# A change to a kernel

A Trainium2 kernel in raw Bass. Each change is traced through the code before it is run; then its result is given, and at the end why.

## The inputs

From the reference program:

~~~python
D_MODEL = 1024
BATCH = 1
SEQ = 256
DEPTH = 2
MEM_LEN = 256
D_FF = 2816
LN_EPS = 1e-5
RMS_EPS = 1e-6
ROPE_THETA = 10000.0
DEEPNORM_ALPHA = (2 * DEPTH) ** 0.25
DEEPNORM_BETA = (8 * DEPTH) ** -0.25
Q_BLOCK = 128
NEG_INF = -1e30
N_BRANCHES = 4
GMLP_CHUNK = 128
GMLP_GROUPS = 4
GMLP_WIDTH = 512
GMLP_GROUP_DIM = GMLP_WIDTH // GMLP_GROUPS
CONV_WIDTH = 512
CONV_K = 3
MLA_HEADS = 8
MLA_Q_RANK = 256
MLA_KV_RANK = 128
MLA_NOPE = 64
MLA_ROPE = 32
MLA_V = 64
NSA_HEADS = 8
NSA_KV_GROUPS = 2
NSA_HPG = NSA_HEADS // NSA_KV_GROUPS
NSA_DIM = 64
NSA_KV_WIDTH = NSA_KV_GROUPS * NSA_DIM
CMP_BLOCK = 32
CMP_STRIDE = 16
SLC_BLOCK = 64
SLC_TOPK = 8
WINDOW = 512
XATTN_HEADS = 4
XATTN_DIM = 128
IN_SPLITS = (GMLP_WIDTH, GMLP_WIDTH,
             CONV_WIDTH, CONV_WIDTH, CONV_WIDTH,
             MLA_Q_RANK, MLA_KV_RANK, MLA_ROPE,
             NSA_HEADS * NSA_DIM) + (NSA_KV_WIDTH,) * 6 + (NSA_HEADS * 3,) + (D_MODEL,) * N_BRANCHES
IN_WIDTH = sum(IN_SPLITS)
def setup_inputs(seed=0):
    out = dict(first_inputs(seed))
    for name, value in second_inputs(seed + 1).items():
        if name != "x":
            out[name + "_2"] = value
    return out
def setup_inputs(seed=0):
    import zlib
    import numpy as np
    out = dict(_drawn_inputs(seed))
    spreads = {}
    factors = {'b_in': 5.232,
     'gmlp_ln_g': 8.0,
     'gmlp_ln_b': 8.0,
     'gmlp_bs': 8.0,
     'mla_qnorm_g': 8.0,
     'mla_kvnorm_g': 8.0,
     'nsa_pe_k': 25.384,
     'nsa_pe_v': 8.0,
     'ple_norm_2': 14.339,
     'gla_gate_bias_2': 3.507,
     'gla_head_norm_2': 3.908,
     'lru_conv_b_2': 3.083,
     'lru_ba_2': 64.0,
     'lru_bx_2': 42.167,
     'hgrn_lb_logits_2': 8.0,
     'hgrn_head_norm_2': 2.842}
    for name, (base, spread) in spreads.items():
        noise = np.random.default_rng([zlib.crc32(name.encode()), seed]).standard_normal(out[name].shape)
        drawn = base * np.exp(spread * noise) if base else spread * noise
        out[name] = __import__('jax').numpy.asarray(drawn.astype(out[name].dtype))
    for name, factor in factors.items():
        out[name] = (out[name] * factor).astype(out[name].dtype)
    return out
~~~

## The kernel

This version passes the check below. Parts that the changes do not touch are left out, as marked.

~~~python
from contextlib import ExitStack
import numpy as np
import concourse.bass as bass
from concourse import mybir
P = 128
F32 = mybir.dt.float32
F32R = mybir.dt.float32r
BF16 = mybir.dt.bfloat16
ACT = mybir.ActivationFunctionType
ALU = mybir.AluOpType
AX = mybir.AxisListType
D = 1024
T = 256
DC = D // P
# ... lines 15 to 19 left out
LN_EPS, RMS_EPS = 1e-5, 1e-6
# ... lines 21 to 23 left out
Z_CC, Z_CH, Z_CB, Z_U, Z_N = 18, 22, 26, 30, 34
# ... lines 25 to 40 left out
        return DEPTH * len(ASIDE) + len(ASIDE_GLA) + ASIDE_HGRN.index(name)
    return stage * len(ASIDE) + ASIDE.index(name)
# ... lines 43 to 49 stand in the diff
             + 4 + 4 + 4 + 4)
    second = 2 * ffn + DC + 2
# ... lines 52 to 54 left out
def column_plan():
    plan, at = {}, 0
    sizes = []
    for l in range(DEPTH):
        sizes += [(f"ln{i}_{k}{l}", DC) for i in range(1, 5) for k in "gb"]
        sizes += [(f"b_in{l}", Z_N + Z_GATES), (f"gln_g{l}", 4), (f"gln_b{l}", 4), (f"conv{l}", 12),
                  (f"qn{l}", 2), (f"kvn{l}", 1), (f"pe_k{l}", 32), (f"pe_v{l}", 32)]
        sizes += [(f"ffn_g{l}_{i}", DC) for i in range(2)] + [(f"mix_g{l}", DC), (f"ple_g{l}", DC),
# ... lines 63 to 117 left out
    after = (p[None] > p[:, None]) * NEG
# ... lines 119 to 141 left out
def build_program(nc, stream, small, table, masks, mix_w, mix_b, wcmp, x_in, mem_in, p_in, out):
# ... lines 143 to 146 left out
    with ctx:
# ... lines 148 to 154 left out
        X = sb("X", [P, DC, T])
        XHB = sb("XHB", [P, DC, T + 2], F32R)
        XLB = sb("XLB", [P, DC, T + 2], F32R)
        XH, XL = XHB[:, :, 0:T], XLB[:, :, 0:T]
        W8 = sb("W8", [P, DC, T])
        M = sb("M", [P, DC, T])
        Z = sb("Z", [P, Z_N, T])
        G = sb("G", [P, 2, DC, T])
# ... lines 163 to 177 left out
        S3 = sb("S3", [P, 512])
# ... lines 179 to 194 left out
        Y = ctx.enter_context(nc.psum_tensor("Y", [P, 4, 512], F32))
        R = ctx.enter_context(nc.psum_tensor("R", [P, RING, 512], F32))
        raw_landed = [sem(f"raw_landed{i}") for i in range(RAW)]
        hi_done, lo_done, block_begun = sem("hi_done"), sem("lo_done"), sem("block_begun")
        chunk_ready = sem("chunk_ready")
        bank_taken = [sem(f"bank_taken{i}") for i in range(RING)]
        small_landed, x_landed, wcmp_landed = sem("small_landed"), [sem("x_landed0"), sem("x_landed1")], sem("wcmp_landed")
        x_scaled, x_final, head_ready, head_hi, head_split, head_taken = (sem("x_scaled"), sem("x_final"), sem("head_ready"),
# ... lines 203 to 212 left out
        gelu_arg, gelu_tanh, tanh_done = sem("gelu_arg"), sem("gelu_tanh"), sem("tanh_done")
# ... lines 214 to 230 left out
        def col(name, i=0, k=1):
            a = cols[name][0]
            return SM[:, a + i:a + i + k]
# ... lines 234 to 247 left out
        SQ, RS = Y[:, 3, T:2 * T], Y[:, 3, 0:T]
# ... lines 249 to 268 left out
        def _(sp):
            sp.dma_start(raw[:, 0, :], stream[0]).then_inc(raw_landed[0], 16)
            for h in range(2):
                sp.dma_start(X[:, 4 * h:4 * h + 4, :], x_in[:, 4 * h:4 * h + 4, :]).then_inc(x_landed[h], 16)
# ... lines 273 to 286 left out
        def _(pool):
            pool.memset(ZB[:, :], 0.0).then_inc(pool_const, 1)
            pool.memset(EPS[:, 0:1], LN_EPS).then_inc(pool_const, 1)
            pool.memset(EPS[:, 1:2], RMS_EPS).then_inc(pool_const, 1)
# ... lines 291 to 305 left out
        def _(pe):
# ... lines 307 to 328 left out
            def dense(hi, lo, k_tiles=DC, ready=None, width=T, passed=None):
                s = weights()
                for j in range(8 // k_tiles):
                    o = claim()
                    for k in range(k_tiles):
                        if ready is not None and j == 0:
                            ready(k)
                        a = (j * k_tiles + k) * P
                        three(o[:, 0:width], (slice(None), s, slice(a, a + P)), hi[:, k, :], lo[:, k, :], k == 0,
                              k == k_tiles - 1, begins=j == 0 and k == 0, end=chunk_ready if k == k_tiles - 1 else passed)
            def together(n, hi, lo, ready, width=T, lead=0):
                slots, outs = [], []
                def product(j, k):
                    w = (slice(None), slots[j], slice(k * P, k * P + P))
                    o = outs[j][:, 0:width]
                    i = pe.matmul(o, wh[w], hi[:, k, :], start=k == 0, stop=False, skip_group_check=True)
                    if k == 0 and j == 0:
                        i.then_inc(block_begun, 1)
                    i = pe.matmul(o, wh[w], lo[:, k, :], start=False, stop=False, skip_group_check=True)
                    if k == DC - 1 and j > 0:
                        i.then_inc(block_begun, 1)
                    i = pe.matmul(o, wl[w], hi[:, k, :], start=False, stop=k == DC - 1, skip_group_check=True)
                    if k == DC - 1:
                        i.then_inc(chunk_ready, 1)
                for j in range(n):
                    slots.append(weights())
                    outs.append(claim())
                    for k in range(lead):
                        if j == 0:
                            ready(k)
                        product(j, k)
                for k in range(lead, DC):
                    ready(k)
                    for j in range(n):
                        product(j, k)
# ... lines 364 to 382 left out
            def from_dve(k=1):
                pe.wait_ge(dve_pe, t.up(dve_pe, k))
# ... lines 385 to 388 left out
            def split_ready(k):
# ... lines 390 to 398 left out
            def need(s, k=1):
                pe.wait_ge(s, t.up(s, k))
# ... lines 401 to 403 left out
            def means(wait):
                o = claim()
                for c in range(DC):
                    wait(c)
# ... lines 408 to 453 left out
            def stats(n, wait):
                o = claim()
                for c in range(n[0]):
                    wait(c)
                    i = pe.matmul(o[:, 0:T], ONES, n[1](c), start=c == 0, stop=c == n[0] - 1, skip_group_check=True)
                i.then_inc(chunk_ready, 1)
            def norm(n, src, mean, wait=None, centring=None, scaling=None):
                if mean:
                    stats((n, src), wait)
                if centring is not None:
                    centring()
                stats((n, lambda c: W8[:, c, :]), lambda c: from_act())
                if scaling is not None:
                    scaling()
            def unscaled_six(hi, lo, width):
                together(3, hi, lo, split_ready, width)
                need(sq_added, 3)
                for c in range(2):
                    i = pe.matmul(SQ, ONES, W8[:, c, :], start=c == 0, stop=c == 1, skip_group_check=True)
                i.then_inc(sum_ready, 1)
                for _ in range(2):
                    dense(hi, lo, width=width)
                dense(hi, lo, width=width, passed=piece_read)
# ... lines 477 to 724 left out
            def cross():
# ... lines 726 to 770 left out
                for _ in range(2):
                    dense(BH, BL, k_tiles=4)
                return first
            def gla():
                c = mixer0_chunks()
                base = t.n["chunk"]
# ... lines 777 to 792 stand in the diff
                for j in range(8):
                    three(claim()[:, 0:T], (slice(None), s, slice(j * P, j * P + P)), BH[:, j % 4, :], BL[:, j % 4, :], True, True,
# ... lines 795 to 804 left out
                tokens_major(XH, XL, between=transposed_keys)
                dense(XH, XL)
# ... lines 807 to 845 left out
            def hgrn():
# ... lines 847 to 891 left out
                def aside(c):
# ... lines 893 to 911 left out
                    if c == 11:
                        head_sums(2)
# ... lines 914 to 922 stand in the diff
                evicted(11)
                outer(0)
                for c in range(16):
                    dense(XH, XL)
                    aside(c)
                first = t.n["chunk"]
                together(3, BH, BL, piece_ready)
                for _ in range(DC - 3):
                    dense(BH, BL)
                return first
            pe.wait_ge(pool_const, 5)
            xs = lambda c: X[:, c, :]
# ... lines 935 to 937 left out
            for l in range(DEPTH):
                means(lambda c: from_dve())
                first = mixer(l)
                from_dve()
                dense(BH, BL)
                means(lambda c, f=first: taken(f + c))
                for _ in range(3):
                    dense(BH, BL)
                first = cross()
                ffn("ln", lambda c, f=first: taken(f + c))
                if l + 1 < DEPTH:
                    ffn("ln", lambda c: from_dve())
                else:
# ... lines 951 to 957 stand in the diff
                    pe.wait_ge(p_split, l + 1)
                    for _ in range(2):
                        dense(BH[:, 2:4, :], BL[:, 2:4, :], k_tiles=2)
                norm(DC, None, False, scaling=project)
                together(2, XH, XL, split_ready)
                for c in range(DC - 2):
                    dense(XH, XL)
            norm(DC, None, False)
            assert t.n["block"] == NB, (t.n["block"], NB)
        @block.scalar
        def _(act):
            t = Tally()
            t.n.update(hi=0, chunk=0, begun=1)
            def split_next():
                n = t.n["hi"]
                if t.it is None and n >= NB:
                    return
                act.wait_ge(raw_landed[n % RAW], t.up(("raw", n % RAW), 16))
                if n >= SPLIT:
                    act.wait_ge(block_begun, t.up("begun"))
                t.up("hi")
                act.activation(wh[:, n % SPLIT, :], raw[:, n % RAW, :], ACT.Copy).then_inc(hi_done, 1)
            def step(i):
                i.then_inc(act_step, 1)
                act.wait_ge(act_step, t.up(act_step))
# ... lines 983 to 988 left out
            def from_dve(k=1):
                act.wait_ge(dve_act, t.up(dve_act, k))
            def chunk():
                m = t.n["chunk"]
                act.wait_ge(chunk_ready, t.up("chunk"))
                t.up(("round", m % RING))
                return m, R[:, m % RING, :]
            def skip(k):
                for _ in range(k):
                    m = t.n["chunk"]
                    t.up("chunk")
                    t.up(("round", m % RING))
            def take(i, m, wait=True):
                i.then_inc(bank_taken[m % RING], 1)
                if wait:
                    act.wait_ge(bank_taken[m % RING], t.value(("round", m % RING)))
# ... lines 1005 to 1010 left out
            def need(s, k=1):
                act.wait_ge(s, t.up(s, k))
# ... lines 1013 to 1017 left out
            def piece(c, gain):
                from_dve()
                give_dve(act.activation(XH[:, c, :], X[:, c, :], ACT.Identity, scale=gain(c)))
                if c % 2 == 1:
                    act.activation(flat(W8[:, c - 1:c + 1, :]), flat(X[:, c - 1:c + 1, :]), ACT.Square).then_inc(x_squared, 1)
            def pieces(gain, bias=None, table=True):
                if table:
                    act.preload_act_table_set("natural_log_exp_and_others")
                if bias is not None:
                    give_dve(act.activation(XHB[:, :, T:T + 2], bias.unsqueeze(2).to_broadcast([P, DC, 2]), ACT.Copy))
                for c in range(DC):
                    piece(c, gain)
# ... lines 1030 to 1037 left out
            def late_root(eps, keep=False):
                need(sum_ready)
                step(act.activation(S2[:, 0:T], SQ, ACT.Ln, scale=1.0 / D, bias=EPS[:, eps:eps + 1]))
                give_dve(act.activation(S3[:, 0:T], S2[:, 0:T], ACT.Exp, scale=-0.5))
                if not keep:
                    act.preload_act_table_set("exp_and_others")
            def piece_again(c, src):
                act.wait_ge(piece_read, t.up(piece_read))
                give_dve(act.activation(XH[:, c, :], src, ACT.Copy))
            def last_again(src):
                act.wait_ge(chunk_ready, t.value("chunk"))
                give_dve(act.activation(XH[:, DC - 1, :], src, ACT.Copy))
# ... lines 1050 to 1100 left out
            def norm(n, src, mean, scale, eps, bias, hi, keep=False, squared=None, made=None):
                act.preload_act_table_set("natural_log_exp_and_others")
                if mean:
                    skip(1)
                for c in range(n):
                    from_dve()
                    give_pe(act.activation(W8[:, c, :], src(c), ACT.Square))
                    if squared is not None:
                        squared(c)
                rstd(n, scale, eps)
                if not keep:
                    act.preload_act_table_set("exp_and_others")
                if hi is not None:
                    for c in range(n):
                        from_dve()
                        b = 0.0 if bias is None else bias(c)
                        give_dve(act.activation(hi[:, c, :], W8[:, c, :], ACT.Identity, bias=b))
                        if made is not None:
                            made(c)
# ... lines 1120 to 1149 left out
            def plain(dst, scale=1.0, wait=False):
                m, o = chunk()
                take(act.activation(dst, o[:, 0:T], ACT.Copy, scale=scale), m, wait)
            def mixer(l):
                def z(c):
                    split_next()
                    m, o = chunk()
                    take(act.activation(Z[:, c, :], o[:, 0:T], ACT.Identity, bias=col(f"b_in{l}", c)), m, wait=False)
# ... lines 1158 to 1163 left out
                def root(name, at, scale, eps, sem_):
                    o = ready(name)
                    step(act.activation(S2[:, at:at + T], o[:, 0:T], ACT.Ln, scale=scale, bias=EPS[:, eps:eps + 1]))
                    act.activation(S3[:, at:at + T], S2[:, at:at + T], ACT.Exp, scale=-0.5).then_inc(sem_, 1)
                def up():
# ... lines 1169 to 1171 left out
                    for j in range(4):
                        m, o = chunk()
                        act.activation(KM[0:64, 2 * j, :], o[0:64, 0:T], ACT.Copy)
                        take(act.activation(KM[64:128, 2 * j + 1, :], o[64:128, 0:T], ACT.Copy), m, wait=False)
                    for tt in range(TT):
                        m, o = chunk()
                        take(act.activation(VM[:, tt, :], o, ACT.Copy), m, wait=False)
# ... lines 1179 to 1182 left out
                def aside(c):
# ... lines 1184 to 1191 left out
                    if c == 7:
                        for j in range(3):
                            act.wait_ge(lat_scaled, 3 * l + j + 1)
                            act.activation(BH[:, j, :], W8[:, j, :], ACT.Copy).then_inc(lat_hi, 1)
# ... lines 1196 to 1262 left out
                def gate(b, c):
# ... lines 1264 to 1266 left out
                    take(act.activation(G[:, b % 2, c, :], o[:, 0:T], ACT.Tanh, scale=0.5, bias=NB_IN[:, j:j + 1]), m, wait=False)
# ... lines 1268 to 1298 left out
            def cross(bias):
# ... lines 1300 to 1309 left out
                def shifted(c):
                    need(x_scaled)
                    act.activation(X[:, c, :], X[:, c, :], ACT.Identity, bias=bias(c)).then_inc(x_final, 1)
# ... lines 1313 to 1327 left out
                for tt in range(TT):
                    m, o = chunk()
                    take(act.activation(Z[:, 8 + 2 * tt:10 + 2 * tt, :].rearrange("p a t -> p (a t)"), o, ACT.Copy), m, wait=False)
# ... lines 1331 to 1338 left out
                for _ in range(4):
                    split_next()
                skip(DC)
# ... lines 1342 to 1344 left out
            def gla(after):
                c = mixer0_chunks()
                base = t.n["chunk"]
                def column(z, scale=1.0):
                    split_next()
                    plain(Z[:, z, :], scale)
                def twice(z, second, func, **how):
                    split_next()
# ... lines 1353 to 1368 stand in the diff
                need(lam_abs)
                step(act.activation(LC[:, 3, :], LC[:, 3, :], ACT.Exp, scale=-1.0))
# ... lines 1371 to 1377 left out
                for j in range(2, 4):
                    twice(c["xg"] + j, G[:, 1, 4 + j, :], ACT.Square)
                act.preload_act_table_set("exp_and_others")
                split_next()
                for j in range(8):
                    m, o = chunk()
                    take(act.activation(W8[:, j, :], o[:, 0:T], ACT.Tanh, scale=0.5, bias=LC[:, 1 + j // 4, j % 4:j % 4 + 1]), m,
                         wait=j == 7)
# ... lines 1386 to 1400 left out
                act.activation(g, g, ACT.Tanh, scale=0.7978845608028654 * 0.044715).then_inc(gelu_tanh, 1)
# ... lines 1402 to 1404 left out
                for tt in range(TT):
                    m, o = chunk()
                    take(act.activation(flat(Z[:, 26 + 2 * tt:28 + 2 * tt, :]), o, ACT.Copy), m, wait=False)
# ... lines 1408 to 1424 left out
                for j in range(4):
                    m, o = chunk()
                    act.activation(M[:, 4 + j, :], o[:, 0:T], ACT.Tanh, scale=0.5).then_inc(tanh_done, 1)
# ... lines 1428 to 1433 left out
            def hgrn(after):
# ... lines 1435 to 1437 left out
                def silu_part(c):
# ... lines 1439 to 1442 left out
                    act.activation(W8[:, c % 8, :], o[:, 0:T], ACT.Tanh, scale=0.5).then_inc(tanh_done, 1)
# ... lines 1444 to 1456 left out
                def values(b):
                    for tt in range(TT):
                        m, o = chunk()
                        v = G[:, 1, :, :].rearrange("p (t b c) k -> p t b (c k)", t=2, b=2)[:, tt, b, :]
                        take(act.activation(v, o, ACT.Copy), m, wait=False)
# ... lines 1462 to 1465 left out
                def aside(c):
# ... lines 1467 to 1485 left out
                    if c == 14:
                        act.preload_act_table_set("natural_log_exp_and_others")
# ... lines 1488 to 1499 stand in the diff
                logs(1)
                split_next()
# ... lines 1502 to 1536 left out
            for l in range(DEPTH):
                pieces(lambda c: col(f"ln1_g{l}", c), col(f"ln1_b{l}", 0, DC))
                skip(1)
# ... lines 1540 to 1546 left out
                pieces(lambda c: col(f"ln3_g{l}", c), col(f"ln3_b{l}", 0, DC))
                ffn("ln", eps=0)
                t.up(y_ready, 4)
                if l + 1 < DEPTH:
                    pieces(lambda c: col(f"ln4_g{l}", c), col(f"ln4_b{l}", 0, DC))
                    ffn("ln", eps=0)
                    t.up(y_ready, 4)
                else:
                    norm(DC, xs, True, 1.0 / D, 0, None, None, keep=True)
            for l in range(DEPTH):
                rms = lambda: norm(DC, xs, False, 1.0 / D, 1, None, XH)
# ... lines 1558 to 1564 stand in the diff
                    act.wait_ge(in_landed, t.up(in_landed, 16))
                    give_dve(act.activation(BH[:, 2:4, :], G[:, 0, 0:2, :], ACT.Copy))
                def projected(c):
                    if c % 4 == 0:
                        split_next()
                    plain(M[:, c, :])
                ffn("rms", embed, eps=1)
                t.up(y_ready, 4)
                norm(DC, xs, False, 1.0 / D, 1, None, XH, made=projected)
                m = t.n["chunk"] - 1
                act.wait_ge(bank_taken[m % RING], t.value(("round", m % RING)))
                for c in range(DC):
                    split_next()
                    m, o = chunk()
                    take(act.activation(W8[:, c, :], o[:, 0:T], ACT.Tanh, scale=0.5), m)
                    act.sem_inc(act_dve, 1)
                    t.up(act_dve)
            norm(DC, xs, False, 1.0 / D, 1, None, None)
            for q in range(4):
                act.wait_ge(stored_ready, 2 * q + 2)
                act.dma_start(out[:, 2 * q:2 * q + 2, :], X[:, 2 * q:2 * q + 2, :]).then_inc(out_stored, 16)
            act.wait_ge(out_stored, 64)
        @block.vector
        def _(dve):
            t = Tally()
            t.n.update(chunk=0)
            def step(i):
                i.then_inc(dve_step, 1)
                dve.wait_ge(dve_step, t.up(dve_step))
            def give_act(i):
                i.then_inc(dve_act, 1)
                dve.wait_ge(dve_act, t.up(dve_act))
# ... lines 1597 to 1601 left out
            def chunk():
                m = t.n["chunk"]
                dve.wait_ge(chunk_ready, t.up("chunk"))
                t.up(("round", m % RING))
                return m, R[:, m % RING, :]
            def skip(k):
                for _ in range(k):
                    m = t.n["chunk"]
                    t.up("chunk")
                    t.up(("round", m % RING))
            def take(i, m):
                i.then_inc(bank_taken[m % RING], 1)
                dve.wait_ge(bank_taken[m % RING], t.value(("round", m % RING)))
# ... lines 1615 to 1661 left out
            def ffn(kind, late=None, gain=None, bias=None):
                hidden = {"first": hidden_first, "rms": hidden_rms, "ln": hidden_ln}[kind]
                def scaled(c):
                    step(stt(X[:, c, :], X[:, c, :], gain(c), S3[:, 0:T], ALU.mult, ALU.mult))
                    step(ts_(X[:, c, :], X[:, c, :], bias(c), None, ALU.add))
# ... lines 1667 to 1683 left out
                if late is not None:
                    late()
                hidden(FC - 1)
            def piece_of_x(c, gain):
                from_act()
                give_pe(stt(XL[:, c, :], X[:, c, :], gain(c), XH[:, c, :].bitcast(F32), ALU.mult, ALU.subtract))
                if c in (4, 6, 7):
                    need(x_squared, 2 if c == 4 else 1)
                    w = flat(W8[:, 0:2, :])
                    give(tt_(w, w, flat(W8[:, 2 * (c // 2) - 2 if c < 7 else 6:2 * (c // 2) if c < 7 else 8, :]), ALU.add), sq_added)
            def late_root(eps):
                from_act()
                y, u = S3[:, 0:T], RS
# ... lines 1697 to 1702 stand in the diff
            def entry_ln(gain, bias):
                from_act()
# ... lines 1705 to 1707 left out
                for c in range(DC):
                    i = stt(X[:, c, :], o[:, 0:T], -1.0 / D, X[:, c, :], ALU.mult, ALU.add)
                    if c < DC - 1:
                        give_act(i)
                    else:
                        take(i, m)
                        dve.sem_inc(dve_act, 1)
                        t.up(dve_act)
                    if c > 0:
                        piece_of_x(c - 1, gain)
                piece_of_x(DC - 1, gain)
                late_root(LN_EPS)
# ... lines 1720 to 1727 left out
            def need(s, k=1):
                dve.wait_ge(s, t.up(s, k))
            def give(i, s):
                i.then_inc(s, 1)
                dve.wait_ge(s, t.up(s))
            def roots(stage, j, buffers, o2, gain):
# ... lines 1734 to 1736 left out
                step(stt(o, o, width * RMS_EPS, y, ALU.add, ALU.mult))
# ... lines 1738 to 1740 left out
            def piece_low(j, src):
                need(outs_hi)
                give(tt_(flat(BL[:, 2 * j:2 * j + 2, :]), src, flat(BH[:, 2 * j:2 * j + 2, :]).bitcast(F32), ALU.subtract),
# ... lines 1744 to 1754 stand in the diff
                    take(stt(X[:, c, :], X[:, c, :], alpha, o[:, 0:T], ALU.mult, ALU.add), m)
                    if gain is not None:
                        dve.sem_inc(dve_act, 1)
                        t.up(dve_act)
                        if c > 0:
                            piece_of_x(c - 1, gain)
                if gain is not None:
                    piece_of_x(DC - 1, gain)
            def sharpen(scale, eps):
                from_act()
                m, o = chunk()
                y, u = S3[:, 0:T], o[:, T:2 * T]
                step(stt(u, o[:, 0:T], eps / scale, y, ALU.add, ALU.mult))
                step(stt(u, u, -0.5 * scale, y, ALU.mult, ALU.mult))
                take(stt(y, u, 1.5, y, ALU.add, ALU.mult), m)
            def norm(n, src, mean, scale, eps, gain, bias, hi, lo, between=0, behind=0, made=None):
                if mean:
                    m, o = chunk()
                    for c in range(n):
                        i = stt(src(c), o[:, 0:T], -scale, src(c), ALU.mult, ALU.add)
                        if c < n - 1:
                            give_act(i)
                        else:
                            take(i, m)
                            dve.sem_inc(dve_act, 1)
                            t.up(dve_act)
                skip(between)
                sharpen(scale, eps)
                skip(behind)
                def low(c):
                    from_act()
                    s = W8[:, c, :] if bias is None else src(c)
                    give_pe(tt_(lo[:, c, :], s, hi[:, c, :].bitcast(F32), ALU.subtract))
                for c in range(n):
                    if hi is None and bias is None:
                        i = stt(src(c), src(c), gain(c), S3[:, 0:T], ALU.mult, ALU.mult)
                        i.then_inc(stored_ready, 1)
                        continue
                    i = stt(W8[:, c, :], src(c), gain(c), S3[:, 0:T], ALU.mult, ALU.mult)
                    give_act(i) if hi is not None else step(i)
                    if hi is None:
                        give_act(ts_(src(c), W8[:, c, :], bias(c), None, ALU.add))
                        if c > 0:
                            made(c - 1)
                        continue
                    if bias is not None:
                        step(ts_(src(c), W8[:, c, :], bias(c), None, ALU.add))
                    if c > 0:
                        low(c - 1)
                if hi is not None:
                    low(n - 1)
                elif made is not None:
                    made(n - 1)
# ... lines 1808 to 1855 left out
            def mixer(l):
# ... lines 1857 to 1877 left out
                def scaled(c):
                    m, o = chunk()
                    step(tt_(Z[:, c, :], o[:, 0:T], S3[:, 0:T], ALU.mult))
                    take(tt_(BQ[:, c:c + 1], o[:, T:T + 1], col(f"b_in{l}", c), ALU.add), m)
                    dve.sem_inc(dve_act, 1)
                    t.up(dve_act)
# ... lines 1884 to 2068 left out
            def gla(after):
# ... lines 2070 to 2076 left out
                give(stt(lam_e, col("lam", 0, 4), -1.0, col("lam", 0, 4), ALU.mult, ALU.max), lam_abs)
                ts_(lam, col("lam", 0, 4), 0.0, None, ALU.min)
# ... lines 2079 to 2091 stand in the diff
                dve.wait_ge(aside_taken[n % 4], n // 4 + 1)
                give(stt(e, x, -1.0, x, ALU.mult, ALU.max), gate_abs)
                step(ts_(x, x, 0.0, 1.0 / 16.0, ALU.min, ALU.mult))
                need(lconv_hi)
                give(tt_(BL[:, 0:4, :], Z[:, 22:26, :], BH[:, 0:4, :].bitcast(F32), ALU.subtract), lconv_split)
# ... lines 2097 to 2099 left out
                give(ts_(lam, lam, 4.0, None, ALU.mult), lam_ready)
# ... lines 2101 to 2106 left out
                give(tt_(cum, c8[:, 0, :].unsqueeze(2).to_broadcast([P, 8, 64]), cum, ALU.subtract), cum_ready)
                evicted(c["xg"] + 3)
                xg, g = Z[:, c["xg"]:c["xg"] + 4, :], G[:, 1, 4:8, :]
                give(stt(g, g, 1.0 / 0.044715, xg, ALU.add, ALU.mult), gelu_arg)
                need(cum_exp)
                k = Z[:, c["k"]:c["k"] + 2, :]
                give(tt_(k, k, e, ALU.mult), k_decayed)
                evicted(18)
                w, v, xr, a = W8[:, 0:4, :], W8[:, 4:8, :], Z[:, 22:26, :], G[:, 0, 4:8, :]
                step(stt(xr, v, 1.0, xr, ALU.add, ALU.mult))
                need(lru_a)
                give(stt(w, G[:, 0, 0:4, :], 1.0, w, ALU.add, ALU.mult), lru_var)
                need(gelu_tanh)
                step(stt(g, g, 1.0, xg, ALU.add, ALU.mult))
# ... lines 2121 to 2131 left out
                need(lru_sqrt)
                step(stt(xr, xr, 0.5, w, ALU.mult, ALU.mult))
                for j in range(4):
                    i = dve.tensor_tensor_scan(G[:, 1, j, :], a[:, j, :], xr[:, j, :], 0.0, ALU.mult, ALU.add)
                step(i)
                skip(c["g"] + 6)
                def gate(j):
                    need(tanh_done)
                    m, o = chunk()
                    take(stt(Z[:, c["g"] + j, :], M[:, 4 + j, :], 1.0, o[:, 0:T], ALU.add, ALU.mult), m)
                def heads(j):
                    o2 = flat(O[:, 2 * j:2 * j + 2, :])
                    give(tt_(o2, o2, flat(Z[:, c["g"] + 2 * j:c["g"] + 2 * j + 2, :]), ALU.mult), outs_scaled)
                def scanned(j):
                    v = slice(2 * j, 2 * j + 2)
                    give(stt(flat(Z[:, 18 + 2 * j:20 + 2 * j, :]), flat(G[:, 1, v, :]), 0.5, flat(g[:, v, :]), ALU.mult, ALU.mult),
# ... lines 2148 to 2165 left out
            def hgrn(after):
# ... lines 2167 to 2170 left out
                ts_(gain, col("hg_hn"), 0.25, None, ALU.mult)
                l0, l1 = col("lb0", 0, DC), col("lb1", 0, DC)
# ... lines 2173 to 2178 stand in the diff
                step(tt_(LB[:, 0, :], LB[:, 0, :], LB[:, 2, :], ALU.mult))
                step(stt(LB[:, 1, :], LB[:, 1, :], 0.5, LB[:, 2, :], ALU.mult, ALU.mult))
                step(tt_(LB[:, 0, :], LB[:, 0, :], LB[:, 1, :], ALU.add))
                step(ts_(LB[:, 2, :], LB[:, 1, :], -1.0, None, ALU.mult))
                for c in range(DC):
                    evicted(c)
                    th = Z[:, 8 + c, :]
                    ts_(W8[:, c, :], th, LB[:, 1, c:c + 1], LB[:, 0, c:c + 1], ALU.mult, ALU.add)
                    step(ts_(th, th, LB[:, 2, c:c + 1], LB[:, 1, c:c + 1], ALU.mult, ALU.add))
                    if c % 4 == 3:
                        v = W8[:, c - 3:c + 1, :]
                        give(ts_(v, v, 2.0 ** -64, None, ALU.max), f_bounded)
                for b in range(2):
                    need(f_logged)
                    for c in range(4 * b, 4 * b + 4):
                        i = dve.tensor_tensor_scan(Z[:, 24 + c, :], tab("reset"), W8[:, c, :], 0.0, ALU.mult, ALU.add)
# ... lines 2195 to 2198 left out
                    give(tt_(cum, tot.unsqueeze(2).to_broadcast([P, 16, 64]), cum, ALU.subtract), cum_ready)
                for b in range(2):
# ... lines 2201 to 2207 stand in the diff
                        ready_of("hgrn", f"o{j - 2}")
                    for n in range(4):
# ... lines 2210 to 2220 left out
                def silu(c):
# ... lines 2222 to 2224 left out
                    take(stt(dst, W8[:, c % 8, :], 1.0, o[:, 0:T], ALU.add, ALU.mult), m)
                o2 = lambda j: flat(Z[:, 24 + 2 * j:26 + 2 * j, :])
                def product(j):
                    give(tt_(o2(j), o2(j), flat(Z[:, 16 + 2 * j:18 + 2 * j, :]), ALU.mult), outs_scaled)
# ... lines 2229 to 2267 left out
            for l in range(DEPTH):
# ... lines 2269 to 2278 left out
                skip(1)
# ... lines 2280 to 2286 left out
                else:
                    norm(DC, xs, True, 1.0 / D, LN_EPS, lambda c: col(f"ln4_g{l}", c), lambda c: col(f"ln4_b{l}", c), None, None,
                         made=lambda c: piece_of_x(c, lambda c: col("ffn_g0_0", c)))
            for l in range(DEPTH):
                if l > 0:
                    for c in range(DC):
                        piece_of_x(c, lambda c: col(f"ffn_g{l}_0", c))
                def rms(gain, behind=0):
                    norm(DC, xs, False, 1.0 / D, RMS_EPS, lambda c: col(gain, c), None, XH, XL, behind=behind)
                def embed():
                    from_act()
                    i = tt_(BL[:, 2:4, :], G[:, 0, 0:2, :], BH[:, 2:4, :].bitcast(F32), ALU.subtract)
                    i.then_inc(p_split, 1)
# ... lines 2300 to 2307 stand in the diff
                add_y(1.0, give_act)
                rms(f"ple_g{l}", behind=8)
                for c in range(DC):
                    skip(1)
                    from_act()
                    step(stt(M[:, c, :], W8[:, c, :], 1.0, M[:, c, :], ALU.add, ALU.mult))
                    give_act(stt(X[:, c, :], M[:, c, :], 0.5, X[:, c, :], ALU.mult, ALU.add))
            norm(DC, xs, False, 1.0 / D, RMS_EPS, lambda c: col("final_g", c), None, None, None)
# ... lines 2316 to 2332 left out
def chunk_blocks(w):
    k, n = w.shape
    t = w.reshape(k // P, P, n // P, P).transpose(2, 0, 1, 3).reshape(-1, 8, P, P)
    return t.transpose(0, 2, 1, 3).reshape(-1, P, 1024)
# ... lines 2337 to 2346 left out
def pack_stream(a):
    parts = []
    for l in range(DEPTH):
# ... lines 2350 to 2358 left out
        parts.append(chunk_blocks(a["mla_wuq"][l][:, idx]))
        kv = a["mla_wukv"][l].reshape(P, 8, 2, 64).transpose(0, 2, 1, 3).reshape(1, P, 1024)
        parts += [kv, zb[Z_UP + 1:]]
        gates = w[:, Z_N * P:]
        half = 2 * D
        parts += [chunk_blocks(gates[:, :half]), chunk_blocks(a["gmlp_wout"][l]), chunk_blocks(a["conv_wout"][l]),
                  chunk_blocks(gates[:, half:]), chunk_blocks(a["mla_wout"][l])]
        rows = np.concatenate([np.r_[64 * c:64 * c + 64, 64 * (4 + c):64 * (4 + c) + 64] for c in range(4)])
        parts += [chunk_blocks(a["nsa_wout"][l][rows]), chunk_blocks(a["w_o"][l])]
        parts += [chunk_blocks(a["xattn_wk"][l]), chunk_blocks(a["xattn_wq"][l]), token_blocks(a["xattn_wv"][l]),
                  chunk_blocks(a["xattn_wo"][l])]
        parts.append(ffn_blocks(a["ffn2_w1"][l], a["ffn2_w3"][l], a["ffn2_w2"][l]))
    for l in range(DEPTH):
        for i in range(2):
            parts.append(ffn_blocks(a["ffn_w1_2"][l, i], a["ffn_w3_2"][l, i], a["ffn_w2_2"][l, i]))
            if i:
                parts += [chunk_blocks(a["ple_proj_2"][l]), chunk_blocks(a["ple_gate_2"][l])]
            elif l == 0:
                w = a["m0_w_in_2"][0]
# ... lines 2378 to 2384 stand in the diff
                    tiles[4 * n:4 * n + 4, :64, :64] = g[0::2]
                    tiles[4 * n:4 * n + 4, 64:, 64:] = g[1::2]
                wo = a["m0_w_out_2"][0].reshape(DC, P, D)[[4, 5, 6, 7, 0, 2, 1, 3]].reshape(D, D)
                parts += [fm[:11], tiles.transpose(1, 0, 2).reshape(1, P, 1024), token_blocks(part(512, 512)), fm[11:],
                          chunk_blocks(wo)]
            else:
                w = a["m1_w_in_2"][0]
                parts += [chunk_blocks(w[:, D:2 * D]), token_blocks(w[:, 2 * D:2 * D + 512]), token_blocks(w[:, 2 * D + 512:3 * D]),
                          chunk_blocks(w[:, :D]), chunk_blocks(w[:, 3 * D:]), chunk_blocks(a["m1_w_out_2"][0])]
    return np.concatenate(parts)
def pack_small(a):
# ... lines 2396 to 2400 left out
    dup = lambda v: np.concatenate([v, v])
    for l in range(DEPTH):
        for i in range(1, 5):
            for k in "gb":
                put(f"ln{i}_{k}{l}", a[f"ln{i}_{k}"][l])
# ... lines 2406 to 2450 left out
~~~

## The check

Each version is built for the chip and then run in the instruction-level simulator with its race detector on. The run must end, and the outputs must be finite and agree with the reference within bounds. A version can fail by a data race, a semaphore race, a deadlock, NaN or inf, wrong values, a read of memory that it has not written, or a refusal by the build. The simulator fills memory that was never written with NaN and refuses most reads of bytes that still belong to an earlier tile.

## Change 1, to the kernel above

~~~diff
--- before.py
+++ after.py
@@ -43,7 +43,7 @@
 def z_chunk(base, c):
     return base + c + (UP_CHUNKS if c > Z_UP else 0)
 def mixer0_chunks():
-    return dict(xr=0, lr=4, k=5, xg=7, q=11, g=13)
+    return dict(lr=0, k=1, xr=3, xg=7, q=11, g=13)
 def count_blocks():
     ffn = 3 * FC
     first = (2 * ffn + Z_N + 3 + Z_GATES + 4 * 4 + DC
@@ -777,16 +777,15 @@
                 spare = lambda name: spare_of("gla", name)
                 def evicted(m):
                     pe.wait_ge(bank_taken[(base + m) % RING], (base + m) // RING + 1)
+                unscaled_six(XH, XL, T)
                 together(3, XH, XL, split_ready)
-                for _ in range(3):
-                    dense(XH, XL)
                 evicted(c["lr"])
                 gu, o = cols["gate_up"][0], spare("gate")
                 for j in range(2):
                     i = pe.matmul(o[:, j * T:j * T + T], SM[0:16, gu + j * P:gu + j * P + P], Z[0:16, c["lr"], :], start=True,
                                   stop=True, skip_group_check=True)
                 i.then_inc(aside_ready, 1)
-                for _ in range(5):
+                for _ in range(2):
                     dense(XH, XL)
                 need(lconv_split)
                 s = weights()
@@ -914,9 +913,8 @@
                         read(3)
                     if c == 13:
                         head_sums(3)
-                together(3, XH, XL, split_ready)
-                for _ in range(5):
-                    dense(XH, XL)
+                unscaled_six(XH, XL, T)
+                together(2, XH, XL, split_ready)
                 tokens_major(XH, XL)
                 tokens_major(XH, XL, between=first_keys)
                 evicted(9)
@@ -951,7 +949,6 @@
                     norm(DC, xs, True, lambda c: from_dve())
             for l in range(DEPTH):
                 ffn("rms")
-                norm(DC, None, False)
                 gla() if l == 0 else hgrn()
                 ffn("rms", lead=6)
                 def project():
@@ -1353,16 +1350,21 @@
                     m, o = chunk()
                     act.activation(Z[:, z, :], o[:, 0:T], ACT.Copy)
                     take(act.activation(second, o[:, 0:T], func, **how), m, wait=False)
-                for j in range(4):
+                late_root(1)
+                skip(6)
+                for _ in range(5):
                     split_next()
-                    skip(1)
-                column(c["lr"])
-                column(c["k"])
-                split_next()
+                for j in range(DC - 1):
+                    need(x_scaled)
+                    piece_again(j, W8[:, j, :])
+                need(x_scaled)
+                last_again(W8[:, DC - 1, :])
+                split_next()
+                split_next()
+                skip(1)
                 o = ready_of("gla", "gate")
                 act.activation(Z[:, 18, :], o[:, 0:T], ACT.Identity, bias=col("gate_b", 0))
                 took_of(act.activation(Z[:, 19, :], o[:, T:2 * T], ACT.Identity, bias=col("gate_b", 1)), "gla", "gate")
-                plain(Z[:, c["k"] + 1, :])
                 act.preload_act_table_set("natural_log_exp_and_others")
                 for j in range(2):
                     twice(c["xg"] + j, G[:, 1, 4 + j, :], ACT.Square)
@@ -1488,12 +1490,34 @@
                         roots("hgrn", 2, ROOTS_H)
                         roots("hgrn", 3, ROOTS_H)
                         act.preload_act_table_set("exp_and_others")
+                def forget(c):
+                    m, o = chunk()
+                    take(act.activation(Z[:, 8 + c, :], o[:, 0:T], ACT.Tanh, scale=0.5), m, wait=False)
+                late_root(1)
                 need(lb_shifted)
                 act.activation(LB[:, 0:2, :], LB[:, 0:2, :], ACT.Exp).then_inc(lb_exp, 1)
-                for c in range(8):
+                split_next()
+                split_next()
+                for c in range(3):
+                    from_dve()
+                    forget(c)
+                split_next()
+                split_next()
+                for c in range(3, 5):
+                    from_dve()
+                    forget(c)
+                split_next()
+                for c in range(DC - 1):
+                    need(x_scaled)
+                    piece_again(c, W8[:, c, :])
+                from_dve()
+                forget(5)
+                need(x_scaled)
+                last_again(W8[:, DC - 1, :])
+                split_next()
+                for c in range(6, 8):
                     split_next()
-                    m, o = chunk()
-                    take(act.activation(Z[:, 8 + c, :], o[:, 0:T], ACT.Tanh, scale=0.5), m, wait=False)
+                    forget(c)
                 act.preload_act_table_set("natural_log_exp_and_others")
                 logs(0)
                 split_next()
@@ -1558,7 +1582,7 @@
                 pieces(lambda c: col(f"ffn_g{l}_0", c), table=l > 0)
                 ffn("rms", eps=1)
                 t.up(y_ready, 4)
-                rms()
+                pieces(lambda c: col(f"mix_g{l}", c))
                 (gla if l == 0 else hgrn)(lambda c: col(f"ffn_g{l}_1", c))
                 act.dma_start(G[:, 0, 0:2, :], p_in[l]).then_inc(in_landed, 16)
                 def embed():
@@ -1697,6 +1721,10 @@
                 step(stt(u, SQ, D * eps, y, ALU.add, ALU.mult))
                 step(stt(u, u, -0.5 / D, y, ALU.mult, ALU.mult))
                 step(stt(y, u, 1.5, y, ALU.add, ALU.mult))
+            def scaled_again(gain):
+                step(dve.tensor_copy(RS, S3[:, 0:T]))
+                for c in range(DC):
+                    give(stt(W8[:, c, :], X[:, c, :], col(gain, c), RS, ALU.mult, ALU.mult), x_scaled)
             def low_again(c, src):
                 from_act()
                 give_pe(tt_(XL[:, c, :], src, XH[:, c, :].bitcast(F32), ALU.subtract))
@@ -1744,11 +1772,15 @@
                      outs_split)
             def ybank(c):
                 return Y[:, c // 2, (c % 2) * T:(c % 2) * T + T]
-            def add_y(alpha, give):
+            def add_y(alpha, give, gain=None):
                 for c in range(DC):
                     if c % 2 == 0:
                         dve.wait_ge(y_ready, t.up(y_ready))
                     give(stt(X[:, c, :], X[:, c, :], alpha, ybank(c), ALU.mult, ALU.add))
+                    if gain is not None and c > 0:
+                        piece_of_x(c - 1, gain)
+                if gain is not None:
+                    piece_of_x(DC - 1, gain)
             def add_chunks(alpha, gain=None):
                 for c in range(DC):
                     m, o = chunk()
@@ -2079,13 +2111,28 @@
                 ts_(half_a, col("lru_ba", 0, 4), 0.5, None, ALU.mult)
                 ts_(half_x, col("lru_bx", 0, 4), 0.5, None, ALU.mult)
                 step(ts_(gain[:, 0:1], col("gla_hn"), 0.5, None, ALU.mult))
-                for j in range(4):
+                def conv(j):
                     m, x = chunk()
                     y = Z[:, 22 + j, :]
+                    if j < 3:
+                        step(tt_(x[:, 0:T], x[:, 0:T], S3[:, 0:T], ALU.mult))
                     step(ts_(y, x[:, 0:T], col("lconv", 12 + j), col("lconv_b", j), ALU.mult, ALU.add))
                     for d in range(1, 4):
                         i = stt(y[:, d:T], x[:, 0:T - d], col("lconv", 4 * (3 - d) + j), y[:, d:T], ALU.mult, ALU.add)
                         take(i, m) if d == 3 else step(i)
+                late_root(RMS_EPS)
+                for z in (c["lr"], c["k"], c["k"] + 1):
+                    m, o = chunk()
+                    take(tt_(Z[:, z, :], o[:, 0:T], S3[:, 0:T], ALU.mult), m)
+                scaled_again("mix_g0")
+                conv(0)
+                conv(1)
+                for j in range(4):
+                    low_again(j, W8[:, j, :])
+                conv(2)
+                for j in range(4, DC):
+                    low_again(j, W8[:, j, :])
+                conv(3)
                 dve.sem_inc(lconv_done, 1)
                 x, e = Z[:, 18:20, :], Z[:, 20:22, :]
                 n = aside_number("gla", "gate")
@@ -2173,6 +2220,19 @@
                 step(tt_(LB[:, 2, :], l0, l1, ALU.max))
                 tt_(LB[:, 0, :], l1, LB[:, 2, :], ALU.subtract)
                 give(tt_(LB[:, 1, :], l0, LB[:, 2, :], ALU.subtract), lb_shifted)
+                late_root(RMS_EPS)
+                def scaled(c):
+                    m, o = chunk()
+                    give_act(tt_(o[:, 0:T], o[:, 0:T], S3[:, 0:T], ALU.mult))
+                for c in range(3):
+                    scaled(c)
+                scaled_again("mix_g1")
+                scaled(3)
+                scaled(4)
+                for c in range(DC - 1):
+                    low_again(c, W8[:, c, :])
+                scaled(5)
+                low_again(DC - 1, W8[:, DC - 1, :])
                 need(lb_exp)
                 step(tt_(LB[:, 2, :], LB[:, 0, :], LB[:, 1, :], ALU.add))
                 step(dve.reciprocal(LB[:, 2, :], LB[:, 2, :]))
@@ -2201,7 +2261,7 @@
                     need(cum_exp)
                     k = Z[:, 8 + 4 * b:12 + 4 * b, :]
                     give(tt_(k, k, Z[:, 24 + 4 * b:28 + 4 * b, :], ALU.mult), k_decayed)
-                skip(12)
+                skip(6)
                 def states(j):
                     S = flat(M[:, 4 * (j % 2):4 * (j % 2) + 4, :])
                     if j >= 2:
@@ -2300,8 +2360,7 @@
                     dve.wait_ge(p_split, l + 1)
                 late_root(RMS_EPS)
                 ffn("rms")
-                add_y(1.0, give_act)
-                rms(f"mix_g{l}")
+                add_y(1.0, give_act, lambda c: col(f"mix_g{l}", c))
                 (gla if l == 0 else hgrn)(lambda c: col(f"ffn_g{l}_1", c))
                 late_root(RMS_EPS)
                 ffn("rms", embed)
@@ -2378,7 +2437,7 @@
                 part = lambda s, n, w=w: w[:, s:s + n]
                 lr = columns_of(w, np.r_[1536:1552, [-1] * 112])
                 gates = [part(1024 + P * h, P) for h in (0, 2, 1, 3)]
-                fm = chunk_blocks(np.concatenate([part(1552, 512), lr, part(256, 256), part(2064, 512), part(0, 256)] + gates, 1))
+                fm = chunk_blocks(np.concatenate([lr, part(256, 256), part(1552, 512), part(2064, 512), part(0, 256)] + gates, 1))
                 tiles = np.zeros((8, P, P), w.dtype)
                 for n, name in enumerate(("lru_wa_2", "lru_wx_2")):
                     g = a[name][0]
~~~

### Trace

1. Hunks, in order.
 - `mixer0_chunks`: `lr=0, k=1, xr=3`; the Z chunk indices move.
 - PE `gla`: `unscaled_six`, then `together(3)`; two dense calls after the gate aside instead of five.
 - PE `hgrn`: `unscaled_six` and `together(2)` replace `together(3)` and five dense.
 - PE main: the mix `norm(DC, None, False)` goes.
 - ACT `gla`: `late_root(1)`, `skip(6)`, splits, `piece_again`, `last_again`; the `column` and `plain` calls go.
 - ACT `hgrn`: the same with `forget`. ACT main: `pieces` for `rms()`.
 - DVE: `scaled_again` (RS, W8, `x_scaled`), `add_y` with gain, `gla` `conv`, `hgrn` `scaled`, `skip(6)`, main loop.
 - Host: order of `fm`.

2. Host order against chunks. `fm` is lr (1 block), k (2), xr (4), xg (4), q (2), gates (4). That gives lr=0, k=1, xr=3, xg=7, q=11, g=13, equal to the dict. `fm[:11]` still ends after xg. PE `gla` issues 6+3+2=11 before the tile block, as did 3+3+5. PE `hgrn` issues 6+2=8, as did 3+5. The block total asserted against `NB` is unchanged.

3. The removed norm. PE's `stats` claimed one chunk and waited on eight ACT gives. ACT's `rstd` and eight `give_pe`, and DVE's `sharpen` chunk, leave with it. `base = t.n["chunk"]` and `evicted` follow the ring phase, so the shift of one chunk is absorbed in the printed users.

4. Piece counts. DVE `add_y(..., gain)` gives ACT eight times; ACT `piece` calls `from_dve` eight times and gives DVE eight times; `piece_of_x` takes eight and gives PE eight, for `split_ready(k)` in the first `together`. `x_squared`: ACT increments at c=1,3,5,7; DVE needs 2+1+1=4. The sums add W8[2:4], [4:6], [6:8] into [0:2], giving `sq_added` three times, and PE does `need(sq_added, 3)`. Balanced.

5. Can XH or XL be overwritten early by `piece`? `add_y` first waits `y_ready`, raised after the ffn's final products, and matmuls complete in program order. XH's ffn readers are over. PE writes SQ in Y bank 3 only after `split_ready(7)`, which follows DVE's read of `ybank(7)` in that bank. No collision there.

6. `late_root`. ACT needs `sum_ready`, reads SQ, writes S3 and gives DVE; DVE's `late_root` takes it with `from_act` and refines using RS. `scaled_again` copies S3 to RS in a `step`, then each `stt` reads X from SBUF and RS from PSUM, a single PSUM tensor input as the Trainium skill's PSUM page requires. W8[0:2] was last read by PE's SQ matmuls, before `sum_ready`. The overwrite is ordered.

7. Table set: `pieces` loads `natural_log_exp_and_others`, covering the Ln and Exp in `late_root`, which then loads `exp_and_others`. In `hgrn` the LB Exp runs under that, and its Tanh is in the same set. In `gla` the retained natural-log preload precedes the lambda Exp.

8. Which `gla` chunks need scaling? Chunks 0,1,2 are multiplied by S3 in the loop over lr, k, k+1. Chunks 3,4,5 are `conv(0..2)`, where `if j < 3` multiplies x in place (fp32 into PSUM, one PSUM input). Chunk 6 is `conv(3)`, made from rescaled XH and XL, and is not multiplied. Thus each is scaled once. The old row scaling was X*gain*S3 with X untouched; `scaled_again` forms the same value.

9. Rewriting XH under PE's sixth product. The final dense passes `piece_read` for k=0..6 and `chunk_ready` for k=7. ACT waits `piece_read` seven times. `last_again` waits `t.value("chunk")`: after `skip(6)` in `gla`, or after `forget(5)` in `hgrn`, this is base+6, so chunk base+5 is complete. `low_again` follows ACT's give, so XL is also free. The internal lines of `three` are left out; `end` is used as its final increment.

10. Deadlock over the ring? With Y holding four banks of PSUM's eight, R can hold at most four, so RING=4 is the tight case. `gla` chunk 4 needs chunk 0 taken and chunk 5 needs chunk 1; DVE takes both before any piece. `together(3)` claims 6,7,8 over 2,3,4; `conv(0)` and `conv(1)` precede `low_again(0)`. Chunk 9 needs `conv(2)`, chunk 10 needs `conv(3)`, and neither waits on a later PE product. `hgrn`: chunks 6,7 reuse 2,3, and ACT's `forget(3)` precedes the pieces.

11. `hgrn` exchange order. DVE: S3 root, `scaled(0..2)`, eight `x_scaled`, `scaled(3)`, `scaled(4)`, `low_again(0..6)`, `scaled(5)`, `low_again(7)`. ACT: `forget(0..2)`, `forget(3..4)`, pieces 0..6, `from_dve`, `forget(5)`, `last_again`. Each wait's producer is earlier on the peer. `lb_shifted` is given before DVE's `late_root`, and `lb_exp` is needed after the final low. DVE consumes six chunks and `skip(6)`, equal to the former 12.

12. Splits. `gla` had 4+1+1+1=7 before the gate; now 5+2=7. `hgrn` had 8; now 2+2+1+1+2=8. Let A blocks be split ahead: split s waits for block A+s-SPLIT. With A at most SPLIT, split 5 waits at most for block 5, which begins without any `piece_again`. ACT's `late_root` now precedes the splits, so A must be at least 3; RAW, SPLIT and the ffn's split schedule are left out, so this cannot be closed from the print. In `gla`, `together(3)` needs blocks 6..8 before block 6 begins, which holds with SPLIT at least 4. For `together(2)` with A=3, five splits cover block 7.

13. ACT tallies in `gla`: `skip(6)` plus `skip(1)` is 7, and `twice(c["xg"])` then meets chunk 7. DVE takes 3+4=7. `bank_taken` gets one increment per chunk, with both engines advancing the round.

14. Moved Z reads. PE reads `Z[0:16, c["lr"], :]` after `evicted(c["lr"])`, and DVE's `take` on that write is the increment. k in Z[1:3] is written and later multiplied by DVE. Unprinted uses of fixed Z rows cannot be checked.

15. Later S3 and W8 writers. In `gla`, ACT's Tanh into W8 follows chunks produced after PE saw `lconv_split`, which DVE gives after all `low_again`. In `hgrn`, DVE's W8 writes follow `low_again(7)`, whose `from_act` covers ACT's final W8 read. RS in bank 3 is last read before `low_again(0)`, and the gate aside comes after `split_ready` of all pieces.

16. Weighing: no printed line gives a fault. The riskiest access is the rewrite of XH during PE's sixth product, closed by `act.wait_ge(piece_read, t.up(piece_read))` and `last_again`'s wait on `chunk_ready`. The residual risk is a deadlock from too few blocks split ahead. The forecast is a pass.

Verdict before the run: it passes the check (chance of passing: 82 in 100).

### Result

The version failed with a data race.

~~~text
PsumBankConflict: PSUM bank conflict (core 0): DVE READ(R) and the earlier Activation READ(R) both use PSUM bank 7, partitions 0-31, and nothing orders them: the earlier instruction is Activation instruction #1549 and engine DVE is only synchronized with Activation instructions through #1546.
Prior Instruction I-19380 : ACT Activation wait:S[chunk_ready]>=532 out=[dt.float32@M_set+1792:[[2048, 128], [1, 256]]] in=[dt.float32@R_set+1536:[[2048, 128], [1, 256]], 0, 0.5, 0] func=ActivationFunctionType.Tanh  update:S[tanh_done]++1
Current Instruction I-25272 : DVE TensorScalarPtr wait:S[chunk_ready]>=532 out=[dt.float32@Z_set+3328:[[8704, 128], [1, 256]]] in=[dt.float32@M_set+1024:[[2048, 128], [1, 256]], 1, dt.float32@R_set+1536:[[2048, 128], [1, 256]]] op0=AluOpType.add reverse0=False op1=AluOpType.mult reverse1=False apply_transpose=False is_tensor_scalar_addr=False is_scalar_tensor_tensor=True is_tensor_tensor_scan=False negate_second_output=False  update:S[bank_taken3]++1
~~~

## Trying a fix

Both instructions wait `chunk_ready` >= 532 and read `R_set+1536`, ring slot 3. The Activation one writes `M_set+1792`, which is `M[:, 7, :]`, so j=3 of its Tanh loop. The DVE one reads `M_set+1024`, `M[:, 4, :]`, and writes `Z_set+3328`, `Z[:, 13, :]`, so it is `gate(0)`. DVE is three chunks ahead; its first `need(tanh_done)` covers only the first Tanh, on another chunk. Before the change DVE took four `conv` chunks and `skip(c["g"] + 6)` passed 19, reaching chunk 23. The change adds the loop over `lr`, `k`, `k + 1`, which takes three more, but leaves that skip, so `gate(0)` meets chunk 26. A repair must pass 16 there. The three added takes are real evictions, so the skip is the place. In `hgrn`, six taken plus `skip(6)` already equals the former 12.

~~~diff
--- before.py
+++ after.py
@@ -2182,5 +2182,5 @@
                     i = dve.tensor_tensor_scan(G[:, 1, j, :], a[:, j, :], xr[:, j, :], 0.0, ALU.mult, ALU.add)
                 step(i)
-                skip(c["g"] + 6)
+                skip(c["g"] + 3)
                 def gate(j):
                     need(tanh_done)
~~~

DVE now counts 3 + 4 + 16 = 23 chunks before `gate(0)`, so each gate reads the chunk whose Tanh `tanh_done` announced, and the ring rounds used by `take` agree again. The patch adds no wait or write. The remaining risk is in `hgrn`, which the stopped run may not have reached: its splits, the `scaled` and `forget` exchange, and left-out lines. Its printed counts balance, so a pass is likely. Chance of passing: 88 in 100.

The patched version passed the check.

The pass confirms that three chunks too many were skipped, and that the splits and the `hgrn` exchange, left open in the forecast, hold in the simulator; the patched version was not run on a chip. The patch cures the fault by giving each `gate(j)` the chunk of its own Tanh. It takes back no part of the change. The printed `hgrn` count needs no mending.

## Why change 1 failed

An engine's private chunk tally has to reach each chunk at the index at which PE produced it. The target follows from PE's order: 11 `fm` chunks, 8 tile products, 2 token-major chunks and 2 q chunks stand before g. Before the change, 4 takes and 19 skips met that index, so `need(tanh_done)` put each gate's read after ACT's read of the same bank.

A chip could be harmed too: the Trainium skill's PSUM page says that two engines on one bank and quadrant at the same time collide, two reads included. Apart from that, gate 0 would multiply by the fourth gate's chunk (not run).

The trace in hindsight. Step 13 went wrong. It says "DVE takes 3+4=7" and stops, without carrying the seven to DVE's next use of the tally, `skip(c["g"] + 6)`. It assumed that an unchanged line still fitted. Its sentence that `bank_taken` gets one increment per chunk is false as well: ACT does not take the g chunks, and `gate(0)` would raise the count of chunk 26's slot while chunk 23, its own chunk, got no increment from it. Step 11 did make this check for `hgrn`, where `skip(12)` became `skip(6)`.

Step 2's dict and order of blocks are right, but its indices were never compared with DVE's count at `gate(j)`. Adding the chunks before g in PE's order would have given the target without the old skip, and the patched version meets it.

Step 16's "no printed line gives a fault" is therefore false. Its chosen risk, the rewrite of XH, was not what the check reported, and the deadlock that it feared did not appear in the patched version's run.

To carry over. When a change makes an engine consume chunks that it used to skip, add up that engine's takes and skips as far as its next take, and compare the sum with the producer's index and with the other engine reading that chunk. A completion count such as `tanh_done` protects a bank only while both engines' tallies name the same chunk.
